# A change to a kernel

A Trainium2 kernel in raw Bass. Each change is traced through the code before it is run; then its result is given, and at the end why.

## The inputs

From the reference program:

~~~python
D_MODEL = 1024
BATCH = 1
SEQ = 128
DEPTH = 2
DEC_BATCH = 1
DEC_SEQ = 1024
PAST_LEN = 128
GRID_W = 64
MLA_HEADS = 6
MLA_Q_RANK = 384
MLA_KV_RANK = 256
MLA_NOPE_DIM = 64
MLA_ROPE_DIM = 32
MLA_V_DIM = 64
MLA_QK_DIM = MLA_NOPE_DIM + MLA_ROPE_DIM
MLA_WIDTH = MLA_HEADS * MLA_V_DIM
FNET_GROUPS = 4
FNET_GROUP_DIM = 64
FNET_WIDTH = FNET_GROUPS * FNET_GROUP_DIM
GQA_HEADS = 6
GQA_KV_HEADS = 2
GQA_HEAD_DIM = 64
GQA_GROUP = GQA_HEADS // GQA_KV_HEADS
GQA_WIDTH = GQA_HEADS * GQA_HEAD_DIM
MIX_WIDTH = MLA_WIDTH + FNET_WIDTH + GQA_WIDTH
IN_SIZES = (MLA_Q_RANK, MLA_KV_RANK, MLA_ROPE_DIM, FNET_WIDTH,
            GQA_WIDTH, GQA_KV_HEADS * GQA_HEAD_DIM, GQA_KV_HEADS * GQA_HEAD_DIM)
IN_WIDTH = sum(IN_SIZES)
D_FF = -(-8 * D_MODEL // (3 * 256)) * 256
ROPE_THETA = 10000.0
EPS = 1e-6
Q_BLOCK = 128
kernel_name = "hybrid_mla_fnet_gqa_diffusion_step"
~~~

The reference program's inputs, by name, type and shape:

~~~text
x_prompt: float32 [1, 128, 1024]
x_sample: float32 [1, 1024, 1024]
cache_mla_ckv: float32 [1, 2, 128, 256]
cache_mla_krope: float32 [1, 2, 128, 32]
cache_gqa_k: float32 [1, 2, 128, 2, 64]
cache_gqa_v: float32 [1, 2, 128, 2, 64]
c: float32 [1, 1024]
c_ctx: float32 [1024]
w_ada: float32 [2, 1024, 6144]
b_ada: float32 [2, 6144]
g_norm1: float32 [2, 1024]
g_norm2: float32 [2, 1024]
w_in: float32 [2, 1024, 1568]
g_q_a: float32 [2, 384]
w_q_up: float32 [2, 384, 576]
g_kv_a: float32 [2, 256]
w_kv_up: float32 [2, 256, 768]
g_q_head: float32 [2, 64]
g_k_head: float32 [2, 64]
w_out: float32 [2, 1024, 1024]
w_ffn_gate: float32 [2, 1024, 2816]
w_ffn_up: float32 [2, 1024, 2816]
w_ffn_down: float32 [2, 2816, 1024]
g_final: float32 [1024]
~~~

## The kernel

This version passes the check below. Parts that the changes do not touch are left out, as marked.

~~~python
from contextlib import ExitStack
import numpy as np
import concourse.bass as bass
from concourse import mybir
F32 = mybir.dt.float32
F32R = mybir.dt.float32r
ALU = mybir.AluOpType
ACT = mybir.ActivationFunctionType
AX_X = mybir.AxisListType.X
P = 128
D_MODEL, DEPTH, EPS = 1024, 2, 1e-6
CTX, LAT, PAST = 128, 1024, 128
T = CTX + LAT
KEYS = CTX + PAST + LAT
KT = KEYS // P
DK = D_MODEL // P
G, GW = 3, T // 3
NOPE, ROPE, VD, HEADS = 64, 32, 64, 6
QR, KVR = 384, 256
D_FF = 2816
CHUNKS = D_FF // (2 * P)
MLA_SCALE = (NOPE + ROPE) ** -0.5
GQA_SCALE = VD ** -0.5
# ... lines 24 to 26 left out
IN_TILES = [("u", 672, 128), ("u", 800, 128), ("cq", 0, 128), ("cq", 128, 128), ("cq", 256, 128),
            ("ckv", 384, 128), ("ckv", 512, 128), ("kr", 640, 32), ("gk", 1312, 128), ("gv", 1440, 128),
            ("gq", 928, 128), ("gq", 1056, 128), ("gq", 1184, 128)]
N_IN, N_DFT, N_QUP, N_KVUP, N_OUT, N_FFN = len(IN_TILES), 2 * (LAT // P), 3, 2, DK, 6 * CHUNKS
U_DFT = N_IN
U_QUP = U_DFT + N_DFT
U_KVUP = U_QUP + N_QUP
U_OUT = U_KVUP + N_KVUP
U_FFN = U_OUT + N_OUT
UNITS = U_FFN + N_FFN
RING, STAGES = 6, 3
def loads_through(u):
    return sum(2 if U_QUP <= v < U_OUT else 1 for v in range(u % STAGES, u + 1, STAGES))
STAGE_LOADS = [loads_through(UNITS - STAGES + s) for s in range(STAGES)]
assert UNITS % RING == 0 and U_FFN % RING == 0 and RING % STAGES == 0
ROW = {"u": 0, "cq": 256, "ckv": 640, "gk": 896, "gq": 1024}
# ... lines 43 to 47 left out
E_K = E_V + KT
KGW, KG = KEYS // 4, 4
EVJ = E_K + 3 * KG
EV_SLOTS = 6
# ... lines 52 to 54 left out
R_DFT = 15
# ... lines 56 to 65 left out
assert len(R_USES) % RO_SLOTS == 0
# ... lines 67 to 70 left out
    total, after = [0] * slots, []
# ... lines 72 to 75 left out
EV_AFTER, EV_TOTAL = store_counts([ev_stores(e) for e in range(EVJ)], EV_SLOTS)
RO_AFTER, RO_TOTAL = store_counts([k for _, _, k in R_USES], RO_SLOTS)
def r_loads(kind, t):
    return {"cq": 1, "ckv": 1, "gk": 6, "gq": 6}.get(kind) or (10 if t == 0 else 8)
RL_AFTER, RL_TOTAL = store_counts([r_loads(k, t) for k, t, _ in R_JOBS], 2)
# ... lines 81 to 86 stand in the diff
    return s % 9 == 8
def chunk_no(s, c=0):
    return 25 * (s // 9) + 3 * (s % 9) + c
# ... lines 90 to 96 left out
def build(nc, a, o):
    ctx = ExitStack()
    with ctx:
# ... lines 100 to 113 left out
        w_hi = keep("w_hi", [P, RING, 1024], F32R)
        w_lo = keep("w_lo", [P, RING, 1024], F32R)
        w_in_st = keep("w_stage", [P, STAGES, 1024])
        wk = keep("wk", [P, 4, GW])
        kst = place("kst", [P, KEYS], F32, at[0] - 4 * GW * 4)
# ... lines 119 to 137 left out
        neg_max = keep("neg_max", [P, TILES])
        exp_sum = keep("exp_sum", [P, TILES])
        exp_inv = keep("exp_inv", [P, TILES])
        ph = at[0]
        def phase(first, *tensors):
            got, off = [], ph + first
# ... lines 144 to 146 left out
            assert off <= room, (tensors[-1][0], off - room)
# ... lines 148 to 161 left out
        qst, vst, mq_hi, mq_lo, mk_hi, mk_lo, mv, gq2, gk2, gk_lo, gv2, pt_hi, pt_lo, o_bot, o_sum = phase(
            0, ("qst", [P, T], F32), ("vst", [P, KT, VD], F32), ("mq_hi", [P, T], F32R), ("mq_lo", [P, T], F32R),
            ("mk_hi", [P, KEYS], F32R), ("mk_lo", [P, KEYS], F32R), ("mv", [P, KT, P], F32R),
            ("gq2", [P, T], F32R), ("gk2", [P, KEYS], F32R), ("gk_lo", [P, KEYS], F32R), ("gv2", [P, KT, P], F32R),
# ... lines 166 to 183 left out
        s_gq = dram("s_gq", (HEADS, VD, T))
        s_gk = dram("s_gk", (2, VD, KEYS))
        s_v = dram("s_v", (KEYS, 8, VD))
        s_cc = dram("s_cc", (KVR, CTX))
        s_mix = dram("s_mix", (16, 64, T))
        def sem(name):
            return ctx.enter_context(nc.semaphore(name))
# ... lines 191 to 197 stand in the diff
        sq_done, stat_mm, stat_y0 = sem("sq_done"), sem("stat_mm"), sem("stat_y0")
        newt_a, newt_b, stat_rs = sem("newt_a"), sem("newt_b"), sem("stat_rs")
        nx_mul, nx_mod, nx_hi, nx_done = sem("nx_mul"), sem("nx_mod"), sem("nx_hi"), sem("nx_done")
        u_loaded, u_split = sem("u_loaded"), sem("u_split")
        ch_mm, ch_hi, ch_lo = sem("ch_mm"), sem("ch_hi"), sem("ch_lo")
        r_loaded = [sem(f"r_loaded{i}") for i in range(2)]
        r_sq, r_dve, r_use = sem("r_sq"), sem("r_dve"), sem("r_use")
        r_stored = [sem(f"r_stored{i}") for i in range(RO_SLOTS)]
        dve_step = sem("dve_step")
        cq_loaded, cq_split, ckv_split = sem("cq_loaded"), sem("cq_split"), sem("ckv_split")
        cache_loaded, cache_stored, ctx_loaded, nat_stored = (
            sem("cache_loaded"), sem("cache_stored"), sem("ctx_loaded"), sem("nat_stored"))
        gv_copied = sem("gv_copied")
        tr_mm, tr_ev = sem("tr_mm"), sem("tr_ev")
        q_loaded, k_loaded, v_loaded = sem("q_loaded"), sem("k_loaded"), sem("v_loaded")
        prep_hi, prep_q, prep_k, prep_v = sem("prep_hi"), sem("prep_q"), sem("prep_k"), sem("prep_v")
        s_mm, max_done, exp_done, inv_done, p_done = (
            sem("s_mm"), sem("max_done"), sem("exp_done"), sem("inv_done"), sem("p_done"))
        t_mm, pt_hi_done, pt_lo_done = sem("t_mm"), sem("pt_hi_done"), sem("pt_lo_done")
        pv_mm, bot_done, o_done, o_stored = sem("pv_mm"), sem("bot_done"), sem("o_done"), sem("o_stored")
        mix_loaded = [sem(f"mix_loaded{i}") for i in range(4)]
        mix_hi, mix_split = sem("mix_hi"), sem("mix_split")
        out_mm, out_add = sem("out_mm"), sem("out_add")
        gate_mm, up_mm, silu_done, act_f, act_h, act_done = (
            sem("gate_mm"), sem("up_mm"), sem("silu_done"), sem("act_f"), sem("act_h"), sem("act_done"))
        down_mm, down_add = sem("down_mm"), sem("down_add")
        pre_loaded, pre_const, pre_ident, pre_tr, pre_vec, pre_silu, pre_tab = (
            sem("pre_loaded"), sem("pre_const"), sem("pre_ident"), sem("pre_tr"), sem("pre_vec"), sem("pre_silu"),
            sem("pre_tab"))
        x_loaded = [sem(f"x_loaded{i}") for i in range(2)]
        x_tr, x_ev_act, x_ev_dve = sem("x_tr"), sem("x_ev_act"), sem("x_ev_dve")
        ada_loaded = [sem(f"ada_loaded{i}") for i in range(ADA_SLOTS)]
        ada_mm, ada_ev = sem("ada_mm"), sem("ada_ev")
        y_mod, y_tr, y_ev_act, y_ev_dve = sem("y_mod"), sem("y_tr"), sem("y_ev_act"), sem("y_ev_dve")
        y_stored = [sem(f"y_stored{i}") for i in range(2)]
# ... lines 233 to 254 left out
        def unit_width(u):
            if u < U_DFT:
                return DK * IN_TILES[u][2]
            if U_QUP <= u < U_KVUP:
                return HEADS * (NOPE + ROPE)
            if U_KVUP <= u < U_OUT:
                return HEADS * (NOPE + VD)
            return 1024
        def wtiles(u, n):
            s = u % RING
            w = unit_width(u) if u < U_FFN else 1024
            return [t[:, s, 0:w].rearrange("p (k n) -> p k n", n=n) for t in (w_hi, w_lo)]
        block = ctx.enter_context(nc.Block())
        settled = {nc.sync: sem("settled_sp"), nc.gpsimd: sem("settled_pool"), nc.tensor: sem("settled_pe")}
        def settle(eng):
            eng.sem_inc(settled[eng], 1)
        @block.sync
        def _(sp):
# ... lines 273 to 302 left out
            with sp.Fori(0, DEPTH) as l:
                def load_unit(u, src, dst_shape=None, c0=0, c1=None):
                    s = u % STAGES
                    sp.wait_ge(unit_split, l * UNITS + u + 1)
                    settle(sp)
                    dst = w_in_st[:, s, c0:c1 or unit_width(u)]
                    if dst_shape:
                        dst = dst.rearrange("p (k n) -> p k n", n=dst_shape)
                    sp.dma_start(dst, src).then_inc(unit_loaded[s], 16)
                def wait_ev_stored(jobs):
# ... lines 313 to 315 left out
                    for s, v in sorted(need.items()):
                        sp.wait_ge(ev_stored[s], l * EV_TOTAL[s] + v)
                        settle(sp)
                def wait_ro_stored(uses):
# ... lines 320 to 322 left out
                    for s, v in sorted(need.items()):
                        sp.wait_ge(r_stored[s], l * RO_TOTAL[s] + v)
                        settle(sp)
                def load_r(r):
                    kind, t, g = R_JOBS[r]
                    s = r % 2
                    if r >= 2:
                        sp.wait_ge(r_dve, l * len(R_JOBS) + r - 1)
                        settle(sp)
                    def get(dst, src):
                        sp.dma_start(dst, src).then_inc(r_loaded[s], 16)
                    if kind in ("cq", "ckv"):
                        if g == 0:
                            first = [x_[0] for x_ in IN_TILES].index(kind)
                            wait_ev_stored(range(G * first, G * (first + (3 if kind == "cq" else 2))))
                        k = 3 if kind == "cq" else 2
                        rows = s_in[ROW[kind]:ROW[kind] + k * P, cols(g)]
                        get(r_raw[:, s, 0:k, :], rows.rearrange("(k p) t -> p k t", p=P))
                    elif kind in ("gk", "gq"):
                        u = [x_[0] for x_ in IN_TILES].index(kind) + t
                        wait_ev_stored([G * u + g])
                        r0 = ROW[kind] + t * P
                        get(r_raw[:, s, 0, :], s_in[r0:r0 + P, cols(g)])
                        for q in range(4):
                            q2 = q ^ 1
                            get(r_raw[32 * q:32 * q + 32, s, 1, :], s_in[r0 + 32 * q2:r0 + 32 * q2 + 32, cols(g)])
                        get(r_raw[:, s, 2:4, :], a["t_rope_gqa"][:, :, cols(g)])
                    else:
                        wait_ev_stored([E_QUP + 5 * g + 3 + t] + ([G * 7 + g] if t else []))
                        r0, n = (0, 8) if t == 0 else (P, 6)
                        get(r_raw[0:16 * n, s, 0, :], s_qr[r0:r0 + 16 * n, cols(g)])
                        for q in range(n):
                            q2 = q ^ 1
                            get(r_raw[16 * q:16 * q + 16, s, 1, :], s_qr[r0 + 16 * q2:r0 + 16 * q2 + 16, cols(g)])
                        get(r_raw[:, s, 2:4, :], a["t_rope_mla"][:, :, cols(g)])
                for u, (_, c0, w) in enumerate(IN_TILES):
                    load_unit(u, w_in_v[l, :, :, c0:c0 + w], w)
                sp.dma_start(s_v[CTX:CTX + PAST, HEADS:8, :], a["cache_gqa_v"][0, l]).then_inc(gv_copied, 16)
                def load_dft(i):
                    load_unit(U_DFT + i, a["t_seq"][i // 2, :, i % 2, :])
                for i in range(STAGES):
                    load_dft(i)
                wait_ev_stored(range(0, 2 * G))
                sp.wait_ge(ev_mm, l * EVJ + E_DFT)
                sp.dma_start(u_raw[:, :, :], s_in[0:256, :].rearrange("(k p) t -> p k t", p=P)).then_inc(u_loaded, 16)
                wait_ev_stored(range(E_DFT - EV_SLOTS, E_DFT))
                load_r(0)
                load_r(1)
                for i in range(STAGES, N_DFT):
                    load_dft(i)
                    if i - 1 < R_DFT:
                        load_r(i - 1)
                for r in range(N_DFT - 1, R_DFT):
                    load_r(r)
                for k in range(N_QUP):
                    load_unit(U_QUP + k, w_q_up_v[l, k, :, :, 0:NOPE], NOPE, 0, HEADS * NOPE)
                    sp.dma_start(w_in_st[:, (U_QUP + k) % STAGES, HEADS * NOPE:HEADS * (NOPE + ROPE)]
                                 .rearrange("p (h n) -> p h n", n=ROPE), w_q_up_v[l, k, :, :, NOPE:])\
                        .then_inc(unit_loaded[(U_QUP + k) % STAGES], 16)
# ... lines 382 to 384 left out
                for k in range(N_KVUP):
                    load_unit(U_KVUP + k, w_kv_up_v[l, k, 0], NOPE, 0, HEADS * NOPE)
                    sp.dma_start(w_in_st[:, (U_KVUP + k) % STAGES, HEADS * NOPE:HEADS * (NOPE + VD)]
                                 .rearrange("p (h n) -> p h n", n=VD), w_kv_up_v[l, k, 1])\
                        .then_inc(unit_loaded[(U_KVUP + k) % STAGES], 16)
                for r in range(R_DFT, R_NORMED):
                    load_r(r)
# ... lines 392 to 396 left out
                for r in range(R_NORMED, len(R_JOBS)):
                    load_r(r)
# ... lines 399 to 414 left out
                wait_ev_stored(range(EVJ - EV_SLOTS, EVJ))
                sp.wait_ge(cache_stored, (l + 1) * 32)
                settle(sp)
                sp.wait_ge(gv_copied, (l + 1) * 16)
                settle(sp)
                sp.wait_ge(nat_stored, (l + 1) * 48)
                settle(sp)
                def load_mla(p, y):
                    sp.wait_ge(prep_q, y)
                    sp.dma_start(qst[0:NOPE, :], s_qn[p]).then_inc(q_loaded, 16)
                    sp.dma_start(qst[NOPE:96, :], s_qrr[p]).then_inc(q_loaded, 16)
                    sp.wait_ge(prep_k, y)
                    sp.dma_start(kst[0:NOPE, :], s_kn[p]).then_inc(k_loaded, 16)
                    sp.dma_start(kst[NOPE:96, :], s_kr).then_inc(k_loaded, 16)
                    sp.wait_ge(prep_v, y)
                    sp.dma_start(vst[:, :, :], s_v.rearrange("(k q) h d -> h q k d", q=P)[p]).then_inc(v_loaded, 16)
                def load_gqa(p, kv, y):
                    sp.wait_ge(prep_q, y)
                    for half in range(2):
                        sp.dma_start(qst[64 * half:64 * half + 64, :], s_gq[p]).then_inc(q_loaded, 16)
                    sp.wait_ge(prep_k, y)
                    for half in range(2):
                        sp.dma_start(kst[64 * half:64 * half + 64, :], s_gk[kv]).then_inc(k_loaded, 16)
                    sp.wait_ge(prep_v, y)
                    sp.dma_start(vst[:, :, :], s_v.rearrange("(k q) h d -> h q k d", q=P)[HEADS + kv])\
                        .then_inc(v_loaded, 16)
                def store_o(p, pi, g):
                    sp.wait_ge(o_done, pi * GROUPS + g + 1)
                    settle(sp)
# ... lines 444 to 447 left out
                def pair(p, kv, last=False):
                    pi = l * PAIRS + p
                    load_gqa(p, kv, pi * 2 + 1)
                    for g in range(3):
                        store_o(p, pi, g)
                    if not last:
                        load_mla(p + 1, pi * 2 + 2)
                    for g in range(3, GROUPS):
                        store_o(p, pi, g)
                with sp.Fori(0, 3) as p:
                    pair(p, 0)
                with sp.Fori(3, 5) as p:
                    pair(p, 1)
                pair(5, 1, last=True)
                sp.wait_ge(o_stored, (l + 1) * PAIRS * GROUPS * 16)
# ... lines 463 to 469 left out
                with sp.Fori(0, CHUNKS) as c:
                    for j in range(6):
                        s = (U_FFN + j) % STAGES
                        sp.wait_ge(unit_split, l * UNITS + c * 6 + U_FFN + j + 1)
                        if j < 4:
                            src = (w_gate_v, w_up_v)[j % 2][l, c, j // 2]
                            dst = w_in_st[:, s, :].rearrange("p (k n) -> p k n", n=P)
                        else:
                            src = w_down_v[l, c, j - 4]
                            dst = w_in_st[:, s, :].rearrange("p (k n) -> p k n", n=512)
                        sp.dma_start(dst, src).then_inc(unit_loaded[s], 16)
# ... lines 481 to 491 left out
        def _(pool):
# ... lines 493 to 496 left out
            with pool.Fori(0, DEPTH) as l:
                def wait_slot_used(u):
                    if u < 0:
                        pool.wait_ge(down_mm, l * (CHUNKS * G * DK))
                    elif u < U_DFT:
                        pool.wait_ge(ev_mm, l * EVJ + G * (u + 1))
                    elif u < U_QUP - 1:
                        pool.wait_ge(dft_used, l * (N_DFT - 1) + u - U_DFT + 1)
                    elif u < U_OUT:
                        pool.wait_ge(ev_mm, l * EVJ + (E_QUP if u < U_QUP else E_V if u < U_KVUP else EVJ))
                    else:
                        pool.wait_ge(out_mm, l * G * DK + G * (u - U_OUT + 1))
                def split_unit(u):
# ... lines 510 to 518 stand in the diff
                    pool.wait_ge(sq_used, n0 + G * DK + 4)
                    for i in range(G * DK):
                        g, k = divmod(i, DK)
                        if k == 0:
# ... lines 523 to 525 left out
                        pool.tensor_tensor(wk[:, i % 4, :], x[:, k, cols(g)], rs[:, g, :], ALU.mult)\
                            .then_inc(nx_mul, 1)
                for u in range(4):
                    split_unit(u)
# ... lines 530 to 545 stand in the diff
                            ins = pool.tensor_tensor(mq_lo[0:96, :], qst[0:96, :], mq_hi[0:96, :].bitcast(F32),
                                                     ALU.subtract)
                        else:
                            pool.wait_ge(p_done, tiles_done)
# ... lines 550 to 596 stand in the diff
                    pair(p)
                pair(5, last=True)
                for u in range(U_OUT + 4, U_FFN + 4):
                    split_unit(u)
                norm_mul(l * (2 * G * DK) + G * DK, l * STATS + STATS - G)
                for u in range(U_FFN + 4, U_FFN + 6):
                    split_unit(u)
                with pool.Fori(1, CHUNKS) as c:
                    for j in range(6):
                        s, st = j, j % STAGES
                        n = l * UNITS + c * 6 + U_FFN + j
                        pool.wait_ge(unit_loaded[st], l * (STAGE_LOADS[st] * 16) + c * (6 // STAGES * 16)
                                     + loads_through(U_FFN + j) * 16)
                        if j < 4:
                            pool.wait_ge((gate_mm, up_mm)[j % 2], l * (CHUNKS * 6) + c * 6 - 6 + 3 * (j // 2 + 1))
                        else:
# ... lines 613 to 619 stand in the diff
                g, k = divmod(i, DK)
                pool.wait_ge(sq_used, (2 * DEPTH + 1) * G * DK + 4)
                pool.wait_ge(stat_rs, DEPTH * STATS + g + 1)
# ... lines 623 to 626 left out
        def _(act):
# ... lines 628 to 657 left out
            with act.Fori(0, DEPTH) as l:
                act.wait_ge(lay_ready, l + 1)
                norm_x(l * STATS, l * (2 * G * DK), 0)
                def store_ev(e, ev):
                    act.wait_ge(ev_done, l * EVJ + e + 1)
# ... lines 663 to 665 left out
                    if e < E_DFT:
                        u, g = divmod(e, G)
                        name, _, w = IN_TILES[u]
                        t = u - [x_[0] for x_ in IN_TILES].index(name)
                        if name == "kr":
                            put(s_qr[6 * ROPE:7 * ROPE, cols(g)], ev[0:ROPE, s, :])
                        elif name == "gv":
                            flat = s_v.rearrange("t h d -> t (h d)")[:, HEADS * VD:8 * VD]
# ... lines 674 to 699 left out
                    elif e < E_K:
                        i = V_ORDER[e - E_V]
                        put(s_v.rearrange("t h d -> t (h d)")[i * P:(i + 1) * P, 0:HEADS * VD], ev[:, s, :])
# ... lines 703 to 706 left out
                def evacuate(e, ev, bank, rows, n, col=0, scale=1.0):
                    s = e % EV_SLOTS
                    act.wait_ge(ev_mm, l * EVJ + e + 1)
                    before = l * EV_TOTAL[s] + (EV_AFTER[e - EV_SLOTS] if e >= EV_SLOTS else 0)
                    act.wait_ge(ev_stored[s], before)
                    nc.scalar.activation(ev[0:rows, s, 0:n], ps[0:rows, bank, col:col + n], ACT.Copy, scale=scale)\
# ... lines 713 to 758 left out
                for r in range(R_DFT):
                    r_root(r)
                    if r + 1 < R_DFT:
# ... lines 762 to 766 left out
                for e in range(E_QUP, E_V):
# ... lines 768 to 770 left out
                    if mt == 2:
                        r_squares(R_DFT + g)
                    if mt == 4:
                        r_root(R_DFT + g)
                        r_store(R_DFT + g)
                for e in range(E_V, EVJ):
# ... lines 777 to 783 left out
                def pair(p):
                    pi = l * PAIRS + p
                    for s in range(TILES + 3):
                        r = s - 2
                        if s - 3 in LAST_OF_GROUP:
                            g = LAST_OF_GROUP.index(s - 3)
                            n = CTX if g % 5 == 4 else 256
                            act.wait_ge(pv_mm, pi * GROUPS + g + 1)
                            act.wait_ge(o_done, pi * GROUPS + g)
                            nc.scalar.activation(o_bot[0:64, 0:n], ps[64:P, 7, 0:n], ACT.Copy).then_inc(bot_done, 1)
                        if 0 <= r < TILES:
                            b, q0 = group_of(r) % 2, P * ((r % 9) % 2)
                            for c, k0, n in chunks_of(r):
                                bank, col = t_place(r, c)
                                act.wait_ge(t_mm, pi * PAIR_CHUNKS + chunk_no(r, c) + 1)
                                if group_of(r) >= 2 and c == 0 and q0 == 0:
                                    act.wait_ge(pv_mm, pi * GROUPS + group_of(r) - 1)
                                nc.scalar.activation(pt_hi[:, b, k0:k0 + n, q0:q0 + P],
                                                     ps[:, bank, col:col + n * P].rearrange("p (k t) -> p k t", t=P),
                                                     ACT.Copy).then_inc(pt_hi_done, 1)
                        if s < TILES:
                            act.wait_ge(max_done, pi * TILES + s + 1)
                            if s >= 2:
                                act.wait_ge(t_mm, pi * PAIR_CHUNKS + chunks_through(s - 2))
                            n = P if is_ctx(s) else T
                            nc.scalar.activation(probs[:, s % 2, 0:n], s_place(s)[:, 0:n], ACT.Exp,
                                                 bias=neg_max[:, s:s + 1], accum_out=exp_sum[:, s:s + 1])\
                                .then_inc(exp_done, 1)
                with act.Fori(0, 5) as p:
                    pair(p)
                pair(5)
# ... lines 815 to 836 left out
        def _(dve):
            nc.vector.memset(ones[:, :], 1.0).then_inc(unit_split, STAGES)
# ... lines 839 to 852 left out
            nc.vector.tensor_tensor(chan_lo[:, :], tab_in[:, 0:256], chan_hi[:, :].bitcast(F32), ALU.subtract)\
                .then_inc(pre_tab, 1)
            nc.vector.tensor_tensor(cseq_lo[:, :, :], tab_in[:, 256:512].rearrange("p (c t) -> p c t", c=2),
                                    cseq_hi[:, :, :].bitcast(F32), ALU.subtract).then_inc(pre_tab, 1)
# ... lines 857 to 882 left out
            def split_norm(n0):
                for i in range(G * DK):
# ... lines 885 to 888 left out
                    nc.vector.tensor_tensor(h_lo[:, k, cols(g)], wk[:, i % 4, :], h_hi[:, k, cols(g)].bitcast(F32),
                                            ALU.subtract).then_inc(nx_done, 1)
            with dve.Fori(0, DEPTH) as l:
                steps = [0]
                def link(ins):
                    steps[0] += 1
                    ins.then_inc(dve_step, 1)
                    dve.wait_ge(dve_step, l * DVE_STEPS + steps[0])
# ... lines 897 to 908 left out
                            out=gs[:, which, :, c], in0=lmod[:, 24 * which + 8:24 * which + 16, c], scalar=1.0,
                            in1=lvec[:, 9 + 8 * which:17 + 8 * which], op0=ALU.add, op1=ALU.mult)
                ins.then_inc(lay_ready, 1)
# ... lines 912 to 917 stand in the diff
                    .then_inc(u_split, 1)
                for i in range(9):
                    dve.wait_ge(ch_hi, l * 9 + i + 1)
                    nc.vector.tensor_tensor(a_lo[:, i, :], ps[:, i % 4, :], a_hi[:, i, :].bitcast(F32), ALU.subtract)\
                        .then_inc(ch_lo, 1)
                def r_job(r):
# ... lines 924 to 931 left out
                    for n, (r_, i, k) in enumerate(R_USES):
# ... lines 933 to 937 left out
                        root_, last = rs[:, r % 3, :], None
                        if kind in ("cq", "ckv"):
                            gain = lvec[:, i:i + 1] if kind == "cq" else lvec[:, 3 + i:4 + i]
                            last = nc.vector.scalar_tensor_tensor(out=out, in0=raw[:, i, :], scalar=gain, in1=root_,
                                                                  op0=ALU.mult, op1=ALU.mult)
                            if kind == "ckv":
                                link(last)
                                last = None
                                for c0, c1, k0 in key_pieces(g):
                                    link(nc.vector.tensor_copy(ckv_hi[:, i, k0:k0 + c1 - c0], out[:, c0:c1]))
                                for c0, c1, k0 in key_pieces(g):
                                    k1 = k0 + c1 - c0
                                    ins = nc.vector.tensor_tensor(ckv_lo[:, i, k0:k1], out[:, c0:c1],
                                                                  ckv_hi[:, i, k0:k1].bitcast(F32), ALU.subtract)
# ... lines 952 to 959 left out
                        if kind in ("gk", "gq", "rope"):
# ... lines 961 to 963 left out
                            last = nc.vector.tensor_tensor(out[0:m, :], raw[0:m, 0, :], raw[0:m, 1, :], ALU.add)
                        if last is not None:
                            last.then_inc(r_use, 1)
                    return last
                def r_end(r):
                    steps_of = [n for n, (r_, _, _) in enumerate(R_USES) if r_ == r]
# ... lines 970 to 975 stand in the diff
                link(nc.vector.tensor_copy(cq_hi[:, :, :], cq_raw[:, :, :]))
                dve.wait_ge(ev_mm, l * EVJ + E_QUP)
                for g in range(G):
                    nc.vector.tensor_tensor(cq_lo[:, :, cols(g)], cq_raw[:, :, cols(g)],
                                            cq_hi[:, :, cols(g)].bitcast(F32), ALU.subtract).then_inc(cq_split, 1)
                for r in range(R_DFT, R_NORMED):
# ... lines 982 to 986 left out
                for i in range(2):
                    dve.wait_ge(tr_mm, l * 8 + i + 1)
                    link(nc.vector.tensor_copy(ckv_hi[:, i, CTX:CTX + PAST], ps[:, 6 + i, 0:P]))
                    nc.vector.tensor_tensor(ckv_lo[:, i, CTX:CTX + PAST], ps[:, 6 + i, 0:P],
                                            ckv_hi[:, i, CTX:CTX + PAST].bitcast(F32), ALU.subtract)\
# ... lines 992 to 1003 left out
                    if i == 0:
                        dve.wait_ge(nat_stored, l * 48)
                    nc.vector.tensor_copy(nat_out[:, c0:c0 + w], ps[:, 6 + i % 2, 0:w]).then_inc(tr_ev, 1)
# ... lines 1007 to 1016 stand in the diff
                            nc.vector.tensor_reduce(neg_max[:, s:s + 1], s_place(s)[:, 0:n], AX_X, ALU.max,
                                                    negate=True).then_inc(max_done, 1)
                        if 1 <= s <= TILES:
                            inverse(pi, s - 1)
                        if s - 3 in LAST_OF_GROUP:
                            g = LAST_OF_GROUP.index(s - 3)
                            n = CTX if g % 5 == 4 else 256
                            dve.wait_ge(bot_done, pi * GROUPS + g + 1)
                            dve.wait_ge(o_stored, (pi * GROUPS + g) * 16)
                            nc.vector.tensor_tensor(o_sum[0:64, 0:n], ps[0:64, 7, 0:n], o_bot[0:64, 0:n], ALU.add)\
                                .then_inc(o_done, 1)
                        if 0 <= r < TILES:
                            b, q0 = group_of(r) % 2, P * ((r % 9) % 2)
                            for c, k0, n in chunks_of(r):
                                bank, col = t_place(r, c)
                                dve.wait_ge(pt_hi_done, pi * PAIR_CHUNKS + chunk_no(r, c) + 1)
                                nc.vector.tensor_tensor(
                                    pt_lo[:, b, k0:k0 + n, q0:q0 + P],
                                    ps[:, bank, col:col + n * P].rearrange("p (k t) -> p k t", t=P),
                                    pt_hi[:, b, k0:k0 + n, q0:q0 + P].bitcast(F32), ALU.subtract)\
# ... lines 1037 to 1043 stand in the diff
                    nc.vector.tensor_copy(h_hi[:, k, cols(g)], wk[:, i % 4, :]).then_inc(mix_hi, 1)
                    dve.wait_ge(mix_hi, l * G * DK + i + 1)
                    nc.vector.tensor_tensor(h_lo[:, k, cols(g)], wk[:, i % 4, :], h_hi[:, k, cols(g)].bitcast(F32),
                                            ALU.subtract).then_inc(mix_split, 1)
# ... lines 1048 to 1060 left out
                with dve.Fori(0, CHUNKS) as c:
                    for j in range(6):
# ... lines 1063 to 1071 left out
                        nc.vector.tensor_tensor(act_lo[:, t, cols(g)], wk[:, 2 + j % 2, :],
                                                act_hi[:, t, cols(g)].bitcast(F32), ALU.subtract).then_inc(act_done, 1)
# ... lines 1074 to 1078 left out
                assert steps[0] == DVE_STEPS, steps[0]
# ... lines 1080 to 1087 left out
        def _(pe):
            def mm3(out, wh, wl, xh, xl, first, last):
                nc.tensor.matmul(out, wh, xh, start=first, stop=False)
                nc.tensor.matmul(out, wh, xl, start=False, stop=False)
                return nc.tensor.matmul(out, wl, xh, start=False, stop=last)
# ... lines 1093 to 1125 left out
            with pe.Fori(0, DEPTH) as l:
                def unit(u, n):
                    pe.wait_ge(unit_split, l * UNITS + u + 1 + STAGES)
                    return wtiles(u, n)
                sum_squares(l * (2 * G * DK))
                for u, (name, _, w) in enumerate(IN_TILES):
                    wh, wl = unit(u, w)
                    for g in range(G):
# ... lines 1134 to 1136 left out
                        if e >= 6:
                            pe.wait_ge(ev_done, l * EVJ + e - 5)
# ... lines 1139 to 1149 left out
                        ins.then_inc(ev_mm, 1)
                pe.wait_ge(u_split, l + 1)
                pe.wait_ge(ev_done, l * EVJ + E_DFT)
# ... lines 1153 to 1170 left out
                ins.then_inc(ev_mm, 1)
# ... lines 1172 to 1181 left out
                for i in range(N_DFT):
                    wh, wl = unit(U_DFT + i, 512)
                    for f in range(2):
                        ah, al = a_part(1 + i // 2, f, i % 2)
                        for half in range(2):
                            ins = mm3(ps[:, 2 * f + half, :], ah, al, wh[:, half, :], wl[:, half, :],
                                      i == 0, i == N_DFT - 1)
                            if i == N_DFT - 1:
                                ins.then_inc(ev_mm, 2)
                    if i < N_DFT - 1:
                        ins.then_inc(dft_used, 1)
                    if i < R_DFT:
                        r_stat(i)
                uq = [unit(U_QUP + k, HEADS * (NOPE + ROPE)) for k in range(N_QUP)]
                for e in range(E_QUP, E_V):
# ... lines 1197 to 1199 left out
                    if e < E_QUP + 4:
                        pe.wait_ge(ev_done, l * EVJ + E_DFT + 1 + 2 * (e % 4 + 1))
                    else:
                        pe.wait_ge(ev_done, l * EVJ + e - 3)
# ... lines 1204 to 1208 left out
                    ins.then_inc(ev_mm, 1)
                    if mt == 4:
                        r_stat(R_DFT + g)
                pe.wait_ge(cache_loaded, (l + 1) * 48)
                for i, (c0, w) in enumerate(((0, P), (P, P), (256, ROPE), (288, P))):
                    if i >= 2:
                        pe.wait_ge(tr_ev, l * 8 + i - 1)
                        settle(pe)
                    nc.tensor.transpose(ps[0:w, 6 + i % 2, 0:P], cache_in[:, c0:c0 + w], ident[:, :]).then_inc(tr_mm, 1)
                uk = [unit(U_KVUP + k, HEADS * (NOPE + VD)) for k in range(N_KVUP)]
                for e in range(E_V, EVJ):
                    pe.wait_ge(ev_done, l * EVJ + e - 3)
                    if e < E_K:
# ... lines 1222 to 1224 left out
                        for k in range(N_KVUP):
                            wh, wl = (t[:, 0, HEADS * NOPE:] for t in uk[k])
                            ins = mm3(ps[:, e % 4, 0:HEADS * VD], ckv_hi[:, k, ks], ckv_lo[:, k, ks], wh, wl,
# ... lines 1228 to 1235 left out
                    ins.then_inc(ev_mm, 1)
                pe.wait_ge(ctx_loaded, (l + 1) * 48)
                for i, w in enumerate((P, P, ROPE, P)):
                    pe.wait_ge(tr_ev, l * 8 + 3 + i)
                    settle(pe)
                    nc.tensor.transpose(ps[:, 6 + i % 2, 0:w], ctx_in[0:w, i, :], ident[0:w, 0:w]).then_inc(tr_mm, 1)
                pe.wait_ge(ev_done, (l + 1) * EVJ)
                pe.wait_ge(tr_ev, (l + 1) * 8)
                settle(pe)
                def pair(p):
                    pi = l * PAIRS + p
                    for s in range(TILES + 3):
                        mla = s < 9
                        if s < TILES:
                            t = s % 9
                            if t == 0:
                                y = pi * 2 + (0 if mla else 1)
                                pe.wait_ge(prep_q, y + 1)
                                pe.wait_ge(prep_k, y + 1)
                            if s >= 2:
                                pe.wait_ge(exp_done, pi * TILES + s - 1)
# ... lines 1257 to 1260 left out
                            for c0, n, k0 in parts:
# ... lines 1262 to 1264 left out
                                if mla:
                                    ins = mm3(out, mq_hi[0:96, qs], mq_lo[0:96, qs], mk_hi[0:96, ks], mk_lo[0:96, ks],
                                              True, True)
                                else:
                                    nc.tensor.matmul(out, gq2[:, qs], gk2[:, ks], start=True, stop=False)
                                    ins = nc.tensor.matmul(out, gq2[0:64, qs], gk_lo[0:64, ks], start=False, stop=True)
                            ins.then_inc(s_mm, 1)
                        if s - 3 in LAST_OF_GROUP:
                            g = LAST_OF_GROUP.index(s - 3)
# ... lines 1274 to 1276 left out
                            pe.wait_ge(o_done, pi * GROUPS + g)
                            if 0 <= s - 3 < TILES - 0 and s - 3 + 1 < TILES and s >= 3:
                                pe.wait_ge(pt_lo_done, pi * PAIR_CHUNKS + chunks_through(s - 3))
                            v2 = mv if g < 5 else gv2
# ... lines 1281 to 1286 left out
                            ins.then_inc(pv_mm, 1)
                        r = s - 2
                        if 0 <= r < TILES:
                            pe.wait_ge(p_done, pi * TILES + r + 1)
                            for c, k0, n in chunks_of(r):
                                bank, col = t_place(r, c)
                                if c == 0 and s - 1 < TILES:
                                    pe.wait_ge(exp_done, pi * TILES + s)
                                if c == 1 and r >= 1:
                                    pe.wait_ge(pt_lo_done, pi * PAIR_CHUNKS + chunks_through(r - 1))
                                if c == 2 and s - 3 in LAST_OF_GROUP:
                                    pe.wait_ge(o_done, pi * GROUPS + LAST_OF_GROUP.index(s - 3) + 1)
# ... lines 1299 to 1322 left out
                with pe.Fori(0, CHUNKS) as c:
                    c6 = l * (CHUNKS * 6) + c * 6
                    c24 = l * (CHUNKS * G * DK) + c * (G * DK)
                    def ffn_unit(j, n):
                        pe.wait_ge(unit_split, l * UNITS + c * 6 + U_FFN + j + 1 + STAGES)
# ... lines 1328 to 1418 left out
~~~

## The check

Each version is built for the chip and then run in the instruction-level simulator with its race detector on. The run must end, and the outputs must be finite and agree with the reference within bounds. A version can fail by a data race, a semaphore race, a deadlock, NaN or inf, wrong values, a read of memory that it has not written, or a refusal by the build. The simulator fills memory that was never written with NaN and refuses most reads of bytes that still belong to an earlier tile. The race detector takes semaphore waits and drains, with what follows from them, as order. Queue order serves between TensorE's matmuls and transposes, except in the row-tile case below; on another engine it does not order a compute instruction's write after an earlier compute instruction's read, whatever the distance. It also counts as data races, when nothing orders them, two engines on one PSUM bank and 32-partition quadrant, reads included; two matmuls from different row tiles of one tiling mode into one bank and quadrant; and two Pool instructions in which different Q7 cores both read or both write the same 16 partitions, the cores being counted from each operand's start partition. A wait on an engine's compute instruction covers its earlier compute instructions. Most reads of SBUF or PSUM bytes last written under another tensor's name are refused, padding included.

## Change 1, to the kernel above

~~~diff
--- before.py
+++ after.py
@@ -81,6 +81,7 @@
 TILES, GROUPS = 18, 10
 LAST_OF_GROUP = [9 * h + e for h in range(2) for e in (1, 3, 5, 7, 8)]
 PAIRS = HEADS
+PREP_AT = (3, 5, 7)
 T_CHUNKS = [(0, 3), (3, 4), (7, 2)]
 V_ORDER = [0] + list(range(2, KT)) + [1]
 def is_ctx(s):
@@ -191,7 +192,7 @@
         unit_loaded = [sem(f"unit_loaded{i}") for i in range(STAGES)]
         unit_hi = sem("unit_hi")
         unit_split = sem("unit_split")
-        dft_used = sem("dft_used")
+        dft_hi, dft_used = sem("dft_hi"), sem("dft_used")
         ev_mm, ev_done = sem("ev_mm"), sem("ev_done")
         ev_stored = [sem(f"ev_stored{i}") for i in range(EV_SLOTS)]
         lay_ready, sq_used = sem("lay_ready"), sem("sq_used")
@@ -510,9 +511,13 @@
                     s, st, w = u % RING, u % STAGES, unit_width(u)
                     pool.wait_ge(unit_loaded[st], l * (STAGE_LOADS[st] * 16) + loads_through(u) * 16)
                     wait_slot_used(u - RING)
-                    settle(pool)
-                    pool.tensor_copy(w_hi[:, s, 0:w], w_in_st[:, st, 0:w]).then_inc(unit_hi, 1)
-                    pool.wait_ge(unit_hi, l * UNITS + u + 1)
+                    if U_DFT <= u < U_QUP:
+                        pool.wait_ge(dft_hi, l * N_DFT + u - U_DFT + 1)
+                    else:
+                        n = l * (UNITS - N_DFT) + (u if u < U_DFT else u - N_DFT)
+                        settle(pool)
+                        pool.tensor_copy(w_hi[:, s, 0:w], w_in_st[:, st, 0:w]).then_inc(unit_hi, 1)
+                        pool.wait_ge(unit_hi, n + 1)
                     pool.tensor_tensor(w_lo[:, s, 0:w], w_in_st[:, st, 0:w], w_hi[:, s, 0:w].bitcast(F32),
                                        ALU.subtract).then_inc(unit_split, 1)
                 def norm_mul(n0, stat0):
@@ -530,16 +535,7 @@
                 norm_mul(l * (2 * G * DK), l * STATS)
                 for u in range(4, U_OUT + 4):
                     split_unit(u)
-                def prep_steps(mla, pi, y):
-                    pairs_done = pi * TILES + (9 if mla == "next" else 0)
-                    groups_done = pi * GROUPS + (5 if mla == "next" else 0)
-                    rows = 96 if mla else P
-                    qh, kh, v2 = (mq_hi, mk_hi, mv) if mla else (gq2, gk2, gv2)
-                    def q_high():
-                        pool.wait_ge(q_loaded, (y + 1) * 32)
-                        pool.wait_ge(s_mm, pairs_done)
-                        settle(pool)
-                        pool.tensor_copy(qh[0:rows, :], qst[0:rows, :]).then_inc(prep_hi, 1)
+                def low_steps(mla, y):
                     def q_low(tiles_done=0):
                         pool.wait_ge(prep_hi, y * 3 + 1)
                         if mla:
@@ -550,47 +546,31 @@
                             ins = pool.tensor_tensor(gq2[64:P, :], qst[64:P, :], gq2[64:P, :].bitcast(F32),
                                                      ALU.subtract)
                         ins.then_inc(prep_q, 1)
-                    def k_high():
-                        pool.wait_ge(k_loaded, (y + 1) * 32)
-                        settle(pool)
-                        pool.tensor_copy(kh[0:rows, :], kst[0:rows, :]).then_inc(prep_hi, 1)
-                    def k_low():
+                        pool.wait_ge(prep_q, y + 1)
+                    def k_low(tiles_done=0):
                         pool.wait_ge(prep_hi, y * 3 + 2)
-                        lo, n = (mk_lo, 96) if mla else (gk_lo, 64)
-                        pool.tensor_tensor(lo[0:n, :], kst[0:n, :], kh[0:n, :].bitcast(F32), ALU.subtract)\
+                        lo, n, hi = (mk_lo, 96, mk_hi) if mla else (gk_lo, 64, gk2)
+                        pool.tensor_tensor(lo[0:n, :], kst[0:n, :], hi[0:n, :].bitcast(F32), ALU.subtract)\
                             .then_inc(prep_k, 1)
-                    def v_high():
-                        pool.wait_ge(v_loaded, (y + 1) * 16)
-                        pool.wait_ge(pv_mm, groups_done)
-                        settle(pool)
-                        pool.tensor_copy(v2[:, :, 0:VD], vst[:, :, :]).then_inc(prep_hi, 1)
-                    def v_low():
+                    def v_low(tiles_done=0):
                         pool.wait_ge(prep_hi, y * 3 + 3)
+                        v2 = mv if mla else gv2
                         pool.tensor_tensor(v2[:, :, VD:P], vst[:, :, :], v2[:, :, 0:VD].bitcast(F32), ALU.subtract)\
                             .then_inc(prep_v, 1)
-                    return [q_high, q_low, k_high, k_low, v_high, v_low]
-                for step in prep_steps("first", l * PAIRS, l * 12):
+                    return q_low, k_low, v_low
+                for step in low_steps(True, l * 12):
                     step()
                 def pair(p, last=False):
                     pi = l * PAIRS + p
-                    steps = {0: prep_steps("", pi, pi * 2 + 1),
-                             1: [] if last else prep_steps("next", pi, pi * 2 + 2)}
+                    steps = [low_steps(False, pi * 2 + 1), () if last else low_steps(True, pi * 2 + 2)]
                     for s in range(TILES):
                         pool.wait_ge(inv_done, pi * TILES + s + 1)
                         settle(pool)
                         n = P if is_ctx(s) else T
                         pool.tensor_scalar(probs[:, s % 2, 0:n], probs[:, s % 2, 0:n], exp_inv[:, s:s + 1], 1.0,
                                            ALU.mult, ALU.mult).then_inc(p_done, 1)
-                        todo = steps[s // 9]
-                        if todo and s % 9 >= 1:
-                            step = todo.pop(0)
-                            if step.__name__ == "q_low":
-                                step(pi * TILES + s + 1)
-                                pool.wait_ge(prep_q, pi * 2 + (2 if s < 9 else 3))
-                                settle(pool)
-                            else:
-                                step()
-                    assert not steps[0] and not steps[1]
+                        if s % 9 in PREP_AT and steps[s // 9]:
+                            steps[s // 9][PREP_AT.index(s % 9)](pi * TILES + s + 1)
                 with pool.Fori(0, 3) as p:
                     pair(p)
                 with pool.Fori(3, 5) as p:
@@ -613,7 +593,7 @@
                             pool.wait_ge(down_mm, l * (CHUNKS * G * DK) + c * (G * DK) - 8 + 4 * (j - 3))
                         settle(pool)
                         pool.tensor_copy(w_hi[:, s, :], w_in_st[:, st, :]).then_inc(unit_hi, 1)
-                        pool.wait_ge(unit_hi, n + 1)
+                        pool.wait_ge(unit_hi, l * (UNITS - N_DFT) + c * 6 + U_FFN - N_DFT + j + 1)
                         pool.tensor_tensor(w_lo[:, s, :], w_in_st[:, st, :], w_hi[:, s, :].bitcast(F32),
                                            ALU.subtract).then_inc(unit_split, 1)
             for i in range(G * DK):
@@ -912,6 +892,17 @@
                 for g in range(G):
                     newton(l * STATS + g, g)
                 split_norm(l * (2 * G * DK))
+                def dft_high(i):
+                    u = U_DFT + i
+                    st, before = u % STAGES, u - RING
+                    dve.wait_ge(unit_loaded[st], l * (STAGE_LOADS[st] * 16) + loads_through(u) * 16)
+                    if before < U_DFT:
+                        dve.wait_ge(ev_mm, l * EVJ + G * (before + 1))
+                    else:
+                        dve.wait_ge(dft_used, l * (N_DFT - 1) + before - U_DFT + 1)
+                    nc.vector.tensor_copy(w_hi[:, u % RING, :], w_in_st[:, st, :]).then_inc(dft_hi, 1)
+                for i in range(RING):
+                    dft_high(i)
                 dve.wait_ge(u_loaded, (l + 1) * 16)
                 link(nc.vector.tensor_copy(u_hi[:, :, :], u_raw[:, :, :]))
                 nc.vector.tensor_tensor(u_lo[:, :, :], u_raw[:, :, :], u_hi[:, :, :].bitcast(F32), ALU.subtract)\
@@ -970,6 +961,8 @@
                     dve.wait_ge(r_use, l * len(R_USES) + steps_of[-1] + 1)
                     nc.vector.memset(eps_t[:, 3:4], 0.0).then_inc(r_dve, 1)
                 for r in range(R_DFT):
+                    if 1 <= r <= N_DFT - RING:
+                        dft_high(RING + r - 1)
                     r_job(r)
                     r_end(r)
                 dve.wait_ge(cq_loaded, (l + 1) * 16)
@@ -1007,10 +1000,31 @@
                 def inverse(pi, s):
                     dve.wait_ge(exp_done, pi * TILES + s + 1)
                     nc.vector.reciprocal(exp_inv[:, s:s + 1], exp_sum[:, s:s + 1]).then_inc(inv_done, 1)
-                def pair(p):
+                def high_steps(mla, tiles_done, groups_done, y):
+                    rows = 96 if mla else P
+                    qh, kh, v2 = (mq_hi, mk_hi, mv) if mla else (gq2, gk2, gv2)
+                    def q_high():
+                        dve.wait_ge(q_loaded, (y + 1) * 32)
+                        dve.wait_ge(s_mm, tiles_done)
+                        nc.vector.tensor_copy(qh[0:rows, :], qst[0:rows, :]).then_inc(prep_hi, 1)
+                    def k_high():
+                        dve.wait_ge(k_loaded, (y + 1) * 32)
+                        nc.vector.tensor_copy(kh[0:rows, :], kst[0:rows, :]).then_inc(prep_hi, 1)
+                    def v_high():
+                        dve.wait_ge(v_loaded, (y + 1) * 16)
+                        dve.wait_ge(pv_mm, groups_done)
+                        nc.vector.tensor_copy(v2[:, :, 0:VD], vst[:, :, :]).then_inc(prep_hi, 1)
+                    return q_high, k_high, v_high
+                for step in high_steps(True, l * PAIRS * TILES, l * PAIRS * GROUPS, l * 12):
+                    step()
+                def pair(p, last=False):
                     pi = l * PAIRS + p
+                    steps = [high_steps(False, pi * TILES, pi * GROUPS, pi * 2 + 1),
+                             () if last else high_steps(True, pi * TILES + 9, pi * GROUPS + 5, pi * 2 + 2)]
                     for s in range(TILES + 3):
                         r = s - 2
+                        if s < TILES and s % 9 + 1 in PREP_AT and steps[s // 9]:
+                            steps[s // 9][PREP_AT.index(s % 9 + 1)]()
                         if s < TILES:
                             dve.wait_ge(s_mm, pi * TILES + s + 1)
                             n = P if is_ctx(s) else T
@@ -1037,7 +1051,7 @@
                                     .then_inc(pt_lo_done, 1)
                 with dve.Fori(0, 5) as p:
                     pair(p)
-                pair(5)
+                pair(5, last=True)
                 for i in range(G * DK):
                     g, k = divmod(i, DK)
                     dve.wait_ge(mix_loaded[i % 4], l * (G * DK // 4 * 16) + (i // 4 + 1) * 16)
~~~

### Trace

1. Hunks in order.
- H1: adds `PREP_AT = (3, 5, 7)`.
- H2: adds semaphore `dft_hi`.
- H3: Pool `split_unit` no longer copies `w_hi` for DFT units and waits `dft_hi`; `unit_hi` is renumbered.
- H4: Pool `prep_steps` becomes `low_steps`; `q_high` leaves (`q_loaded`, `s_mm`).
- H5: `k_high`, `v_high` leave Pool; low steps run at `s % 9` in 3, 5, 7; `q_low` ends on a `prep_q` wait.
- H6: FFN `unit_hi` target renumbered.
- H7: DVE `dft_high(i)` writes `w_hi[:, u % 6]` from `w_in_st[:, u % 3]`; i = 0..5 precede the `u_loaded` wait.
- H8: `dft_high(6..15)` at the top of r = 1..10.
- H9: DVE `high_steps` write `mq_hi`/`mk_hi`/`mv` or `gq2`/`gk2`/`gv2`, incrementing `prep_hi`.
- H10: DVE `pair(5, last=True)`.

2. Constants. N_IN = 13, U_DFT = 13, N_DFT = 16, U_QUP = 29, U_KVUP = 32, U_OUT = 34, U_FFN = 42, N_FFN = 66, UNITS = 108. `unit_split` starts at 3 from the DVE `memset`. The input-tile loop on PE makes 39 `ev_mm` increments, and `wait_ev_stored(range(0, 2 * G))` with `G * u + g` numbering gives E_DFT = 39 (its definition is left out).

3. `unit_hi` counts (H3, H6). Pool copies per layer: 108 − 16 = 92 = `UNITS - N_DFT`. Unit 12 waits 13; unit 29 waits 29 − 16 + 1 = 14; unit 47 waits 32. In the FFN loop c = 1, j = 0 is unit 48 and waits 6 + 42 − 16 + 1 = 33; c = 10, j = 5 waits 60 + 26 + 6 = 92. The sequence has no gap, and layer 1 starts at 93.

4. Can the first six `dft_high` all run before `u_split`? PE stops at `pe.wait_ge(u_split, l + 1)` after the input tiles, and DVE gives `u_split` only after `dft_high(5)`.
- i = 0, u = 13, stage 1, slot 1: before = 7, `ev_mm` ≥ 24, reached in the input loop. SP loads units 13..15 ahead of `u_raw`.
- i = 3, u = 16, stage 1, slot 4: `ev_mm` ≥ 33. SP's `load_dft(3)` follows the `u_raw` load, `wait_ev_stored(range(E_DFT - EV_SLOTS, E_DFT))`, `load_r(0)`, `load_r(1)`, all fed by input-tile stores. It needs `unit_split` ≥ 17, meaning Pool has split unit 13, which needs `dft_hi` ≥ 1. That is available.
- After `load_dft(3)` SP runs `load_r(2)`, because `i - 1 = 2 < R_DFT`. Its first line is `sp.wait_ge(r_dve, l * len(R_JOBS) + r - 1)`, so `r_dve` ≥ 1.
- i = 4, u = 17, stage 2: DVE waits `unit_loaded[2]` ≥ `loads_through(17) * 16`. Stage 2 loads units 2, 5, 8, 11, 14, 17, so the target is 96. The sixth load is `load_dft(4)`, which SP issues only after `load_r(2)`.

5. Who increments `r_dve`? The printed increment is in `r_end`: `nc.vector.memset(eps_t[:, 3:4], 0.0).then_inc(r_dve, 1)`, on DVE. The first `r_end(0)` sits in `for r in range(R_DFT)`, after the `dft_high` loop, the `u_split` step and the nine `ch_lo` steps. In layer 0 `r_dve` is 0 until then. The target in `load_r`, r − 1 for r ≥ 2, fits a count that starts at 0: job r reuses slot `r % 2` after job r − 2 has ended, which is r − 1 increments. A preset like the one on `unit_split` would break that reuse, so the count is 0 here.
The cycle follows. DVE stands in `dft_high(4)` at `unit_loaded[2]` = 80, needing 96. SP stands in `load_r(2)` at `r_dve` = 0, needing 1. The load that would free DVE is behind SP's wait, and the increment that would free SP is behind DVE's wait. Pool stops at unit 17 on the same `unit_loaded[2]`, and PE stops at `u_split`. No schedule avoids this. Before the change DVE had no dependence on `load_dft(4)` ahead of `r_end(0)`; only Pool did.

6. Is a race met before that point? `dft_high(0..3)` reads `w_in_st` after `unit_loaded[st]`. The stage is reloaded only after `unit_split` for the same unit, given by Pool's subtract, which waited `dft_hi`, so the DVE read is covered. The write to `w_hi` slot 1 follows PE's reads of unit 7 through `ev_mm` ≥ 24, and Pool's write and read of that slot for unit 7 precede PE's `unit_split` wait, so order follows through PE. Slots 2, 3, 4 close in the same way with 27, 30, 33. Pool's `w_lo` write keeps `wait_slot_used(u - RING)`. `dft_hi` has one incrementing engine. `unit_loaded[1]` cannot pass its target early, since the next load on stage 1 waits on `unit_split`. A DVE `tensor_copy` into an F32R SBUF tensor already appears as `tensor_copy(u_hi..., u_raw...)`, with the same operand kinds, all in SBUF. The accesses before the stall are ordered.

7. H8, were it reached. `dft_high(6)` at r = 1 has before = 13 and waits `dft_used` ≥ 1; `dft_high(15)` at r = 10 waits `dft_used` ≥ 10, within the 15 per layer. At r = 1 it needs `load_dft(6)`, which comes after `load_r(4)`, waiting `r_dve` ≥ 3, while DVE has given 1. That is a second cycle of the same kind.

8. Attention hunks (H4, H5, H9, H10), briefly. DVE runs high steps at `s % 9` = 2, 4, 6 and Pool low steps at 3, 5, 7. `prep_hi` gets three increments per y, with y = 0..11 per layer: first set y = 0, pair 0 y = 1 and 2, pair 5 only y = 11. Pool's targets `y * 3 + 1..3` match. The waits removed from Pool (`q_loaded`, `k_loaded`, `v_loaded`, `s_mm`, `pv_mm`) reappear on DVE and reach Pool through `prep_hi`. `k_high` has no `s_mm` wait of its own, but the sequencer passed `q_high`'s earlier. For the next MLA set `v_high` runs at s = 15 and waits `pv_mm` ≥ `pi * 10 + 5`, given at s = 11. PE's use of `prep_v` is in lines left out. None of this code runs before the stall.

9. Weighing. The renumbered counts agree and the early accesses are ordered. The cycle of steps 4 and 5, between `dft_high(4)` on DVE and `load_r(2)` on SP, is certain on every schedule and comes in layer 0, ahead of the second cycle in step 7 and of anything in attention. The run should stop there as a deadlock.

Verdict before the run: it deadlocks (chance of passing: 2 in 100).

### Result

The version deadlocked.

~~~text
DeadlockException: Deadlock detected!
simulate(): machine quiescent with 6 timeline(s) still parked — deadlock:
  Core 0: DVE waits for SP, SP waits for DVE.
  The program has branches, so an instruction said to be still to come may never run.
  Core 0: DVE is stuck at I-5684 (RegisterAlu, just before kernel.py:903): unit_loaded2 (Sem102) is 80 and must be >= 96. SP I-237 (DMACopy, kernel.py:312) adds 16 on each pass of its loop, and SP is stuck in that loop at I-430; 17 more instructions would add to it.
  Core 0: SP is stuck at I-430 (EventSemaphore, just before kernel.py:334): r_dve (Sem135) is 0 and must be >= 1. DVE I-5768 (Memset, kernel.py:962) would add 1, but comes 38 instructions after I-5684, where DVE is stuck; 23 more instructions would add to it.
  Core 0: PL is stuck at I-1881 (RegisterAlu, just before kernel.py:521): unit_loaded2 (Sem102) is 80 and must be >= 96. SP I-237 (DMACopy, kernel.py:312) adds 16 on each pass of its loop, and SP is stuck in that loop at I-430; 17 more instructions would add to it.
  Core 0: PE is stuck at I-9531 (RegisterAlu, just before kernel.py:1104): u_split (Sem128) is 0 and must be >= 1. DVE I-5703 (TensorTensor, kernel.py:908) would add 1, but comes 8 instructions after I-5684, where DVE is stuck.
  Core 0: ACT is stuck at I-3433 (Activation, kernel.py:735): ch_mm (Sem129) is 0 and must be >= 1. PE I-9539 (Matmult, kernel.py:1106) would add 1, but comes 7 instructions after I-9531, where PE is stuck; 8 more instructions would add to it.
~~~

## Trying a fix

Steps 4 and 5 found this: DVE in `dft_high(4)` has `unit_loaded2` 80, needs 96; SP before `load_r(2)` has `r_dve` 0, needs 1. Step 7's second cycle has the same slip. A repair must keep `dft_high(i)` behind `r_end(i - 4)` for every i from 4.

~~~diff
--- before.py
+++ after.py
@@ -902,5 +902,5 @@
                         dve.wait_ge(dft_used, l * (N_DFT - 1) + before - U_DFT + 1)
                     nc.vector.tensor_copy(w_hi[:, u % RING, :], w_in_st[:, st, :]).then_inc(dft_hi, 1)
-                for i in range(RING):
+                for i in range(STAGES + 1):
                     dft_high(i)
                 dve.wait_ge(u_loaded, (l + 1) * 16)
@@ -962,6 +962,6 @@
                     nc.vector.memset(eps_t[:, 3:4], 0.0).then_inc(r_dve, 1)
                 for r in range(R_DFT):
-                    if 1 <= r <= N_DFT - RING:
-                        dft_high(RING + r - 1)
+                    if 1 <= r < N_DFT - STAGES:
+                        dft_high(STAGES + r)
                     r_job(r)
                     r_end(r)
~~~

Units 0 to 3 need no `r_dve`. At the top of r, `dft_high(r + 3)` needs `load_dft(r + 3)`, behind `load_r(r + 1)`, which waits `r_dve` ≥ r, already given. Its `dft_used` target, r − 2, also precedes. The calls are 4 plus 12, so `dft_hi` still gets 16 per layer, and each copy precedes the matching `r_stat`. The remaining risk is a hidden fault in the attention hunks, whose traced waits and counts close. Chance of passing: 84 in 100.

The patched version passed the check.

The run confirms that four early copies, with `dft_high(STAGES + r)` at the top of r, end the deadlock; the attention hunks passed with it, and the patched version was not run on a chip. The fault is cured. Copies 4 and 5 no longer precede `u_split`, and later copies start two jobs later. "A repair must keep" holds only for SP's present order: issuing `load_dft` further ahead of `load_r` is another place.

## Why change 1 failed

The deciding rule comes from the code: each engine stops at a `wait_ge`, so nothing behind it is issued. SP's order is the same in the kernel before change 1; there only Pool waited for the load of unit 17, so DVE reached `r_end(0)` without it.

A chip would hang too (not run): the Trainium skill's "Debugging Trainium Hangs" lists an unsatisfiable set of semaphore waits as a cause of hangs.

The trace in hindsight. Steps 4 and 5 decided it, and the message bears them out. Step 2 inferred E_DFT = 39 from the printed loops, because its definition is left out. Step 5 inferred that `r_dve` has no preset, which the message confirms. Step 8 left PE's use of `prep_v` to unseen lines; the patched version keeps the attention hunks, so they clear the checker. The second cycle of step 7 was never reached and is not run alone; the patched version does not have it, since `dft_high(6)` now stands at r = 3, behind `r_end(2)`, which brings `r_dve` to the 3 that `load_r(4)` needs.

To carry over. When a wait on a load moves to another engine, list every wait that the issuing queue passes before that load and check whether any is met only by an increment that the new waiting engine gives later in its own order, or that another engine gives only after such an increment.
